# A change to a kernel

A Trainium2 kernel in raw Bass. Each change is traced through the code before it is run; then its result is given, and at the end why.

## The inputs

From the reference program:

~~~python
D_MODEL = 2048
BATCH = 1
SEQ = 256
DEPTH = 1
DEC_BATCH = 1
DEC_SEQ = 64
PAST_LEN = 256
CHUNK = 64
Q_BLOCK = 128
ATT_HEADS = 8
ATT_HD = 64
ATT_WIDTH = ATT_HEADS * 2 * ATT_HD
ROPE_DIM = ATT_HD // 4
ROPE_THETA = 500000.0
SSM_WIDTH = D_MODEL - ATT_WIDTH
SSM_P = 16
SSM_GROUPS = SSM_WIDTH // SSM_P
SSM_N = 64
DT_MIN = 0.001
DT_MAX = 0.1
IN_WIDTH = 3 * ATT_WIDTH + SSM_WIDTH
PEER_HEADS = 8
PEER_KEYS = 128
PEER_EXPERTS = PEER_KEYS * PEER_KEYS
PEER_QDIM = 256
PEER_HALF = PEER_QDIM // 2
PEER_TOPK = 16
PEER_BLOCK = 128
EPS = 1e-6
NEG_INF = -1e30
kernel_name = 'hymba_diffattn_s5_peer_stream_step'
~~~

The reference program's inputs, by name, type and shape:

~~~text
x_prompt: float32 [1, 256, 2048]
x_sample: float32 [1, 64, 2048]
cache_k: float32 [1, 1, 256, 8, 2, 64]
cache_v: float32 [1, 1, 256, 8, 128]
state_ssm_re: float32 [1, 1, 64, 64]
state_ssm_im: float32 [1, 1, 64, 64]
norm1_g: float32 [1, 2048]
w_in: float32 [1, 2048, 4096]
q_norm_g: float32 [1, 64]
k_norm_g: float32 [1, 64]
lambda_q1: float32 [1, 64]
lambda_k1: float32 [1, 64]
lambda_q2: float32 [1, 64]
lambda_k2: float32 [1, 64]
subln_g: float32 [1, 128]
ssm_a_re: float32 [1, 64, 64]
ssm_a_im: float32 [1, 64, 64]
ssm_log_dt: float32 [1, 64]
ssm_b_re: float32 [1, 64, 64, 16]
ssm_b_im: float32 [1, 64, 64, 16]
ssm_c_re: float32 [1, 64, 16, 64]
ssm_c_im: float32 [1, 64, 16, 64]
ssm_d: float32 [1, 1024]
w_glu: float32 [1, 1024, 1024]
b_glu: float32 [1, 1024]
w_out: float32 [1, 2048, 2048]
norm2_g: float32 [1, 2048]
w_peer_q: float32 [1, 2048, 2048]
peer_keys: float32 [1, 8, 2, 128, 128]
peer_u: float32 [1, 16384, 2048]
peer_v: float32 [1, 16384, 2048]
~~~

## The kernel

This version passes the check below. Parts that the changes do not touch are left out, as marked.

~~~python
import math
import numpy as np
import concourse.bass as bass
from concourse import mybir
from contextlib import ExitStack
F32 = mybir.dt.float32
F32R = mybir.dt.float32r
BF16 = mybir.dt.bfloat16
U32 = mybir.dt.uint32
I32 = mybir.dt.int32
ALU = mybir.AluOpType
ACT = mybir.ActivationFunctionType
AX = mybir.AxisListType
P = 128
D = 2048
T_PROMPT, T_SAMPLE = 256, 64
# ... lines 17 to 19 left out
DC = D // P
COLS = 512
# ... lines 22 to 24 left out
SSM_P, GROUPS, SSM_N = 16, 64, 64
GP = GROUPS // 2
STEP = 8
CH_PROMPT, CH_SAMPLE = T_PROMPT // STEP, T_SAMPLE // STEP
CH = CH_PROMPT + CH_SAMPLE
SEG = CH_SAMPLE
SEGS = CH // SEG
# ... lines 32 to 36 left out
SECS = [48, 48, 32]
SECTIONS = len(SECS)
SEC_AT = [sum(SECS[:s]) for s in range(SECTIONS)]
# ... lines 40 to 42 left out
TP = T_PROMPT
GTB = TP // GT
PICKS = PH * TOPK
PICKED = PICKS // 2
# ... lines 47 to 49 left out
B_IN, B_GLU = 0, N_IN
B_OS = B_GLU + N_GLU
# ... lines 52 to 58 stand in the diff
def gate_batches(block):
    blocks, total = GATE_LAST - GATE_FIRST + 1, TP // 4
    return [m for m in range(total) if GATE_FIRST + m * blocks // total == block]
def gather_at(section, product, k):
    if product == "v":
        slot = (k, SECS[0] + SECS[1] + k, 0)[section] if section == 0 else (None, k, SECS[1] + SECS[2] + k)[section]
    else:
        slot = (None, SECS[0] + k, SECS[1] + k)[section]
# ... lines 67 to 70 left out
def build(nc, io):
    ctx = ExitStack()
    def sb(name, shape, dt=F32):
        return ctx.enter_context(nc.sbuf_tensor(name, shape, dt))
    def sem(name):
        return ctx.enter_context(nc.semaphore(name))
    with ctx:
        ring = sb("ring", [P, SLOTS, BLOCK])
        ident = sb("ident", [P, P])
# ... lines 80 to 82 left out
        w_parts = sb("w_parts", [P, 4, 2, 512], F32R)
        with ExitStack() as front:
            small = front.enter_context(nc.sbuf_tensor("small", [P, 1024], F32))
        h_parts = sb("h_parts", [P, 2, 2, TP], F32R)
        psum = ctx.enter_context(nc.psum_tensor("psum", [P, 8, COLS], F32))
# ... lines 88 to 94 left out
        def at(word, *dims):
            n = math.prod(dims)
            assert word + n <= 29392, (word, dims)
            r = experts[:, word:word + n]
            if len(dims) == 2:
                return r.rearrange("p (a b) -> p a b", a=dims[0])
            if len(dims) == 3:
                return r.rearrange("p (a b c) -> p a b c", a=dims[0], b=dims[1])
            return r
# ... lines 104 to 131 left out
        prm = at(22080, 3, GP)
        sm_ = [at(22176 + 32 * i, GP) for i in range(11)]
        smi = at(22176 + 32 * 11, GP)
# ... lines 135 to 137 left out
        uT, u_half = at(0, 8, T), at(14848, 4, 64)
        UG = at(2560, GROUPS, CH)
# ... lines 140 to 155 stand in the diff
        sq_head = at(14336, 1024)
        rt = at(15872, 4, 128)
# ... lines 158 to 191 left out
        acc = ex(16384, DC * TP).rearrange("p (a b) -> p a b", a=DC)
        rows = [ex(20480 + D * i, D) for i in range(3)]
        xs = ex(26624, D)
# ... lines 195 to 202 left out
        def a_block(s):
            return B_EXP + 2 * SEC_AT[s]
        def b_block(s):
            return a_block(s) + SECS[s]
        B_DVE = b_block(0)
        def bank(b, n=COLS):
            return psum[:, b, 0:n]
# ... lines 210 to 216 stand in the diff
            keys qT sc_mm sc_out gmx gex picks pick_tr iota_ps eqa one gs_mm gs_out gw0 gw1 gm0 gm1
            h_g e_w h_hi h_lo e_o e_acc acc_in x_sv y_out xs_tr xs_rows
            xs_sv eid sid xs_in gr0 gr1 gr2 row_used gelu_s sa_in ys ys_out dve""".split()
        S = {n: sem(n) for n in names}
# ... lines 221 to 251 left out
        def score_banks(u):
            return psum[0:TILES[u // HEADS][1], 4:6, 0:T]
        def in_time(ap):
# ... lines 255 to 260 stand in the diff
            four, g4 = (P, 4, STEP, SSM_P), slice(4 * x, 4 * x + 4)
            powers = [spread(w[:, :, g4].rearrange("p j g -> p g j").unsqueeze(3), *four) for w in (AJR, AJI)]
            outs = [spread(w.rearrange("p (g n) -> p g n", g=GP)[:, g4].unsqueeze(2), *four) for w in (bcin[:, 2, :], bcin[:, 3, :], nci)]
            return (*powers, *outs)
        @block.sync
        def _(sp):
# ... lines 267 to 278 left out
            for b in range(SLOTS, N_IN):
# ... lines 280 to 284 left out
                if b == 12:
                    sp.wait_ge(S["u_sv"], 32)
                    for i in range(STEP):
                        sp.dma_start(UG[16 * i:16 * i + 16, :, :],
                                     io["u_tmp"].rearrange("(g n) (i c) -> n i g c", n=SSM_P, c=CH)[:, i]).then_inc(S["ug"], 16)
            for b in range(N_GLU):
                load("w_glu", b, B_GLU + b)
                if b == 1:
                    sp.wait_ge(S["q_ok"], NT)
                    sp.wait_ge(S["k_ok"], NT)
                    for n, (t0, r) in enumerate(TILES):
# ... lines 296 to 301 stand in the diff
                sp.wait_ge(S["in_out"], NT * (4 + c + 1))
                sp.wait_ge(S["in_fold"], 4 + c + 1)
# ... lines 304 to 315 left out
            sp.dma_start(io["x_tmp"], x2T).then_inc(S["x_sv"], 16)
            load("w_pq", SLOTS, B_PQ + SLOTS)
            sp.wait_ge(S["xn2"], DC)
            sp.wait_ge(S["x_sv"], 16)
# ... lines 320 to 339 left out
            for j in range(4):
                sp.wait_ge(S["e_acc"], 8 * (SECTIONS - 1) + 2 * (j + 1))
                sp.dma_start(io["yT"][:, 4 * j:4 * j + 4, :], acc[:, 4 * j:4 * j + 4, :]).then_inc(S["y_out"], 16)
            sp.wait_ge(S["y_out"], 64)
            sp.wait_ge(S["ys_out"], 16)
            sp.wait_ge(S["h_out"], 32)
# ... lines 346 to 348 left out
        def _(pool):
# ... lines 350 to 352 left out
            for j in range(4):
                two = [slice(4 * j + 2 * k, 4 * j + 2 * k + 2) for k in range(2)]
# ... lines 355 to 359 left out
                pool.memset(c_bd[k], 0.0).then_inc(S["cbx"], 1)
            pool.wait_ge(S["wt_tr"], 16)
# ... lines 362 to 372 stand in the diff
                    pool.wait_ge(S["y_mm"], x - 1)
                pool.tensor_tensor(ca_cols(CA[x % 2][1]), rr, ncim, ALU.mult).then_inc(S["cb"], 1)
                pool.tensor_tensor(ca_cols(tmp_ca[1]), ri, cre, ALU.mult).then_inc(S["cb"], 1)
                pool.wait_ge(S["cb"], 3 * x + 2)
                pool.tensor_tensor(CA[x % 2][1], CA[x % 2][1], tmp_ca[1], ALU.subtract).then_inc(S["cb"], 1)
                pool.wait_ge(S["cb"], 3 * x + 3)
            pool.wait_ge(S["ca"], 8)
            pool.wait_ge(S["k_ok"], NT)
            pool.wait_ge(S["y_sv0"], 16 * STEP)
            pool.dma_start(yT[:, 0:4, :], io["y_tmp"].rearrange("(b p) t -> p b t", p=P)[:, 0:4, :]).then_inc(S["y_in0"], 16)
            pool.wait_ge(S["y_sv1"], 16 * STEP)
            pool.dma_start(yT[:, 4:8, :], io["y_tmp"].rearrange("(b p) t -> p b t", p=P)[:, 4:8, :]).then_inc(S["y_in1"], 16)
            pool.wait_ge(S["o_ok"], NT)
            pool.memset(ones2, 1.0).then_inc(S["ones"], 1)
            def low_parts(first, end):
                with pool.Fori(0, (end - first) // SLOTS) as i:
                    for k in range(SLOTS):
                        for q in range(4):
                            pool.wait_ge(S["w_hi"], i * (4 * SLOTS) + (4 * (first + k) + q + 1))
                            pool.tensor_tensor(w_parts[:, q, 1, :], ring[:, k, 512 * q:512 * (q + 1)], w_parts[:, q, 0, :].bitcast(F32),
# ... lines 393 to 403 stand in the diff
                if g >= 3:
                    pool.wait_ge(S["row_used"], g - 2)
# ... lines 406 to 408 left out
        def _(act):
            act.dma_start(g1, io["norm1_g"]).then_inc(S["g1"], 16)
            def high_piece(b, q):
# ... lines 412 to 415 left out
                act.activation(w_parts[:, q, 0, :], ring[:, b % SLOTS, 512 * q:512 * (q + 1)], ACT.Copy).then_inc(S["w_hi"], 1)
            def high(b):
                for q in range(4):
                    high_piece(b, q)
            def x_high(dc):
                if dc % 4 == 0:
                    act.wait_ge(S[f"x{dc // 4}"], 16)
                act.activation(xd[:, dc, 0:T], x_raw[:, dc, :], ACT.Copy, scale=g1[:, dc:dc + 1]).then_inc(S["x_hi1"], 1)
            def project_out(c, n):
                (t0, r), m = TILES[n], NT * c + n
                if c < 4:
                    dst = (q_tok, k_tok)[c // 2][0:r, n, 512 * (c % 2):512 * (c % 2) + 512]
# ... lines 428 to 433 stand in the diff
                    act.activation(dst, psum[64:128, m % 4, :], ACT.Copy, scale=rstd[64:128, 2:3]).then_inc(S["in_out"], 1)
            def state_weights_out(i):
                act.wait_ge(S["wt_tr"], i + 1)
                if i >= 2:
                    act.wait_ge(S["f_mm"], i - 1)
                act.activation(WTs[:, i % 2, :], bank(6 + i % 2), ACT.Copy).then_inc(S["wt"], 1)
            def kernels_out(i):
                j, half = divmod(i, 2)
# ... lines 442 to 448 stand in the diff
                m = NT * kind + n
                act.wait_ge(S["in_out"], NT * (2 * kind + 2))
                act.wait_ge(S["in_fold"], 2 * kind + 2)
# ... lines 452 to 474 stand in the diff
            def y_high(dc):
                act.wait_ge(S[f"y_in{dc // 4}"], 16)
                act.wait_ge(S["w_used"], 4 * 28 + dc + 1)
                act.activation(x_parts[:, 0, dc, :], yT[:, dc, :], ACT.Copy).then_inc(S["y_hi"], 1)
            def heads_T_out(m):
# ... lines 480 to 482 left out
                act.activation(qkT[:, 8 * kind + 4 * j:8 * kind + 4 * j + 4, t0:t0 + r],
                               bank(4 + m % 4).rearrange("p (a b) -> p a b", a=4)[:, :, 0:r], ACT.Copy).then_inc(S["qkT"], 1)
# ... lines 485 to 490 stand in the diff
                                   scale=HD ** -0.5, accum_out=z[0:r, u % 3, c:c + 1]).then_inc(S["s_exp"], 1)
            def weights_T_out(u):
# ... lines 493 to 499 left out
                act.activation(wT[:, u % 2, 0:full, 0:r], src[:, 0:full, 0:r], ACT.Copy).then_inc(S["wT"], 1)
                if kk % P:
                    act.activation(wT[0:64, u % 2, full, 0:r], src[0:64, full, 0:r], ACT.Copy).then_inc(S["wT"], 1)
# ... lines 503 to 512 left out
            def o_high(m):
# ... lines 514 to 517 left out
                act.activation(x_parts[:, 0, 4 * j:4 * j + 4, t0:t0 + r], bank(4 + m % 4).rearrange("p (a b) -> p a b", a=4)[:, :, 0:r],
                               ACT.Copy).then_inc(S["o_hi"], 1)
            def gate_of_y(k):
# ... lines 521 to 523 left out
                act.activation(zb[k % 3], bank((k + 2) % 4, T), ACT.Sigmoid, bias=b_glu[:, k:k + 1]).then_inc(S["glu_s"], 1)
            def s_high(k):
                act.wait_ge(S["s_ok"], k + 1)
                act.wait_ge(S["w_used"], 4 * B_GLU)
                act.activation(in_time(x_parts[:, 0, 8 + k, :]), by_step(zb[k % 3]), ACT.Copy).then_inc(S["s_hi"], 1)
# ... lines 529 to 535 left out
            def x2_rows_out(c):
                act.wait_ge(S["x2_tr"], c + 1)
                act.activation(x2_rows[0:T_SAMPLE, 512 * c:512 * c + 512], psum[0:T_SAMPLE, 5 + c % 2, :], ACT.Copy).then_inc(S["x2_rows"], 1)
# ... lines 539 to 556 left out
            for p in range(16, 4 * B_PQ + 1):
# ... lines 558 to 569 left out
                if p == 28:
                    act.wait_ge(S["lam_e"], 1)
# ... lines 572 to 577 stand in the diff
                    n, late = divmod(p - Q_NORM[kind], 3)
                    if 0 <= n < NT and late == 0:
# ... lines 580 to 582 left out
                for f in range(6):
                    if p == Y_FILLS[f]:
# ... lines 585 to 618 left out
            for dc in range(DC):
                act.wait_ge(S["xn2"], dc + 1)
                act.activation(x_parts[:, 0, dc, :], xn2T[:, dc, :], ACT.Copy).then_inc(S["x2_hi"], 1)
# ... lines 622 to 625 left out
            def queries_out(c):
                act.wait_ge(S["w_used"], 4 * B_PQ + 16 * (c + 1))
                for k in range(4):
                    act.activation(qT[:, 4 * c + k, :], bank(4 * (c % 2) + k, T), ACT.Copy).then_inc(S["qT"], 1)
            def scores_out(c):
                if c == 0:
                    act.wait_ge(S["x2_sv"], 16)
                for n, (t0, r) in enumerate(TILES):
                    act.wait_ge(S["sc_mm"], NT * c + n + 1)
                    act.activation(sc[0:r, n, COLS * c:COLS * (c + 1)], psum[0:r, 4 * (c % 2) + n, :], ACT.Copy).then_inc(S["sc_out"], 1)
# ... lines 636 to 644 left out
            def gelu(s, k):
                act.wait_ge(S["w_used"], 4 * (a_block(s) + k + 1))
                act.activation(H[:, k, :], bank(k % 2, TP), ACT.Gelu_apprx_tanh).then_inc(S["h_g"], 1)
            def hidden_high(s, k):
# ... lines 649 to 652 left out
                act.activation(h_parts[:, k % 2, 0, :], H[:, k, :], ACT.Copy).then_inc(S["h_hi"], 1)
            def gates_out(m):
# ... lines 655 to 659 left out
                act.activation(stage, bank(2 + m % 3).rearrange("p (t i) -> p i t", t=4), ACT.Copy).then_inc(S["gs_out"], 1)
# ... lines 661 to 668 left out
            act.wait_ge(S["x_sv"], 16)
            for s in range(SECTIONS):
                a, b0, n = a_block(s), b_block(s), SECS[s]
                if s:
# ... lines 673 to 678 stand in the diff
                        high_piece(a + b + 1, q)
                        for j, m in enumerate(gates):
# ... lines 681 to 685 left out
                    if s == 0 and 1 <= b <= 4:
                        act.wait_ge(S["xs_tr"], b)
                        act.activation(xs_rows[0:T_SAMPLE, 512 * (b - 1):512 * b], psum[0:T_SAMPLE, 2 + b % 2, :], ACT.Copy).then_inc(S["xs_rows"], 1)
                    if s == 0 and b == 5:
                        act.wait_ge(S["xs_rows"], 4)
                        act.dma_start(io["xs_tmp"], xs_rows[0:T_SAMPLE, :]).then_inc(S["xs_sv"], 16)
# ... lines 692 to 696 left out
                    if s == 0:
# ... lines 698 to 702 left out
                        if b == SAMPLE_IDS:
                            act.wait_ge(S["eid"], 1)
                            act.wait_ge(S["picks"], NT)
                            for half in range(2):
                                to, of = slice(64 * half, 64 * half + 64), slice(PICKED * half, PICKED * (half + 1))
                                act.dma_start(ids[to, :], eid[0:T_SAMPLE, of]).then_inc(S["sid"], 16)
                                act.dma_start(gs_[to, :], gate[0:T_SAMPLE, 2, of]).then_inc(S["sid"], 16)
# ... lines 710 to 728 left out
        def _(dve):
            chain = Chain(dve, "dve")
            def tt(out, a, b, op):
                return dve.tensor_tensor(out, a, b, op)
# ... lines 733 to 745 left out
            mag, half, full = sm_[0], sm_[1], sm_[2]
# ... lines 747 to 765 left out
            def angles():
# ... lines 767 to 773 left out
                dve.tensor_scalar(half, ang, 0.5, None, ALU.mult).then_inc(S["s5dt"], 1)
# ... lines 775 to 818 left out
            def weighted_inputs(w):
                ri, g8 = w % 2, slice(8 * (w // 2), 8 * (w // 2) + 8)
# ... lines 821 to 828 left out
            def output_blocks(k):
                for par in range(2):
                    of = slice(64 * par, 64 * par + 64)
                    chain.add(dve.tensor_copy(c_bd[k][of, :, 16 * par:16 * par + 16], grp((bcin[:, 2, :], nci)[k])[of]))
                chain.wait()
                dve.sem_inc(S["cbx"], 1)
            def norm_factor():
                dve.wait_ge(S["ss1"], 1)
                var_of(rb1[:, 0:T], bank(4, T), D).then_inc(S["rb"], 1)
# ... lines 838 to 841 left out
            def norm_columns():
                dve.wait_ge(S["rtr"], 1)
                dve.tensor_copy(rstd, bank(5, 384).rearrange("p (n k) -> p n k", n=NT)[:, :, 0]).then_inc(S["rst"], 1)
            def inputs_out(c, ks):
# ... lines 846 to 849 left out
                for k in ks:
                    b, dst, half = 4 * c + k, uT[:, 4 * c + k, :].rearrange("p (i c) -> p c i", i=STEP), u_half[:, k, :]
# ... lines 852 to 855 left out
                    tt(dst[:, CH_PROMPT:CH, :], half.rearrange("p (c i) -> p c i", i=STEP),
                       rb1[:, TP:T].rearrange("p (c i) -> p c i", i=STEP), ALU.mult).then_inc(S["u_out"], 1)
            def fold_in(c):
# ... lines 859 to 861 left out
                dve.scalar_tensor_tensor(dst, psum[0:64, m % 4, :], rstd[0:64, 2:3], dst, ALU.mult, ALU.add).then_inc(S["in_fold"], 1)
            def direct_terms():
                tt(k7.rearrange("p (g n) -> p g n", g=GROUPS), spread(skip.unsqueeze(2), P, GROUPS, SSM_P),
                   spread(dmask.unsqueeze(1), P, GROUPS, SSM_P), ALU.mult).then_inc(S["k7o"], 1)
            def own_products(i):
                dve.wait_ge(S["k7mm"], i + 1)
                dve.wait_ge(S["k7o"], 1)
                tt(k7[:, 512 * i:512 * i + 512], bank(4 + i), k7[:, 512 * i:512 * i + 512], ALU.add).then_inc(S["k7o"], 1)
# ... lines 870 to 879 left out
            def state_inputs_out(grp6):
                k = min(6, GP - 6 * grp6)
                dve.wait_ge(S["f_mm"], min(3 * grp6 + 3, 16))
                if grp6 == 0:
                    dve.wait_ge(S["u_sv"], 32)
                dve.tensor_copy(FS.rearrange("p c (r g) -> p r g c", r=2)[:, :, 6 * grp6:6 * grp6 + k, :],
                                bank(4 + grp6 % 2, 480).rearrange("p (r g c) -> p r g c", r=2, c=CH)[:, :, 0:k, :]).then_inc(S["fs"], 1)
            def states_begin():
                dve.wait_ge(S["fs"], 6)
# ... lines 889 to 897 left out
            def state_step(i):
                by = [spread(a.unsqueeze(1), P, SEGS, 2 * GP) for a in (a8r, a8n)]
                carried(HP[:, :, i + 1, :], FS.rearrange("p (s c) x -> p s c x", s=SEGS)[:, :, i, :], HP[:, :, i, :], *by, t1, t2)
            def carry():
                chain(dve.tensor_copy(HP[:, 1, 0, :], HP[:, 0, SEG, :]))
                for g in (1, 2, 3):
                    carried(HP[:, g + 1, 0, :] if g < 3 else HP[:, g, SEG, :], HP[:, g, SEG, :], HP[:, g, 0, :],
                            AR[:, SEG - 1, :], AN[:, SEG - 1, :], t1[:, 0, :], t2[:, 0, :])
                dve.sem_inc(S["hp"], 1)
            def carry_inside(s):
# ... lines 908 to 918 stand in the diff
                chain(tt(ca_cols(tmp_ca[0]), ri, cim, ALU.mult))
                tt(CA[x % 2][0], CA[x % 2][0], tmp_ca[0], ALU.subtract).then_inc(S["ca"], 1)
                dve.wait_ge(S["ca"], x + 1)
# ... lines 922 to 926 left out
            def heads_normed(kind, n):
# ... lines 928 to 931 left out
                if kind == n == 0:
                    dve.wait_ge(S["tm_mm"], 14)
                    dve.wait_ge(S["tz"], 2)
# ... lines 935 to 945 left out
                dve.sem_inc(S[("q_ok", "k_ok")[kind]], 1)
            def y_low(dc):
                dve.wait_ge(S["y_hi"], dc + 1)
                dve.wait_ge(S["w_used"], 121 + dc // 2)
                tt(x_parts[:, 1, dc, :], yT[:, dc, :], x_parts[:, 0, dc, :].bitcast(F32), ALU.subtract).then_inc(S["y_lo"], 1)
            def unseen_keys():
                dve.wait_ge(S["qkT"], 12)
                for n in range(2):
                    dve.memset(psum[0:64, 4:6, KEYS_OF[n] - 64:KEYS_OF[n]], -1.0e30).then_inc(S["zeros"], 1)
# ... lines 955 to 993 left out
            def gated(k):
                dve.wait_ge(S["glu_s"], k + 1)
                tt(zb[k % 3], zb[k % 3], yT[:, k, :], ALU.mult).then_inc(S["s_ok"], 1)
# ... lines 997 to 999 left out
            def residual(t):
# ... lines 1001 to 1003 left out
                for k in range(4):
                    if t >= 4:
                        dve.wait_ge(S["x2_out"], 4 * c + k + 1)
                    tt(x2T[:, 4 * c + k, :], bank((k + 2) % 4, T), x2T[:, 4 * c + k, :], ALU.add).then_inc(S["x2_out"], 1)
            for p in range(4 * B_PQ):
# ... lines 1009 to 1063 left out
                if p == F_AT + 20:
                    states_begin()
                if F_AT + 21 <= p < F_AT + 25:
                    state_step(2 * (p - F_AT - 21))
                    state_step(2 * (p - F_AT - 21) + 1)
                if p == F_AT + 25:
# ... lines 1070 to 1075 stand in the diff
                    if p == (78 + x if x < 2 else 79 + 4 * x):
                        output_powers(x)
# ... lines 1078 to 1080 left out
                for kind in range(2):
                    n, late = divmod(p - Q_NORM[kind], 3)
# ... lines 1083 to 1107 left out
            var_of(rb2, bank(4, T), D).then_inc(S["rb2"], 1)
# ... lines 1109 to 1173 left out
            dve.tensor_copy(psum[:, 7, 0:PK], iota).then_inc(S["iota_ps"], 1)
# ... lines 1175 to 1180 left out
            dve.wait_ge(S["xs_sv"], 16)
# ... lines 1182 to 1198 left out
            def low(b, q):
# ... lines 1200 to 1202 left out
            def weighted(s, k):
# ... lines 1204 to 1208 left out
                dve.wait_ge(S["h_g"], g + 1)
                gate_k = gstream[c % 2].rearrange("p (b i t) -> p b i t", i=GI, t=GT)[:, :, g % GI, :]
                tt(h, h, gate_k, ALU.mult).then_inc(S["e_w"], 1)
            def hidden_low(s, k):
                dve.wait_ge(S["h_hi"], SEC_AT[s] + k + 1)
                tt(h_parts[:, k % 2, 1, :], H[:, k, :], h_parts[:, k % 2, 0, :].bitcast(F32), ALU.subtract).then_inc(S["h_lo"], 1)
# ... lines 1215 to 1222 stand in the diff
                    dve.tensor_scalar(accs, row, coef[:, 0:1], None, ALU.mult).then_inc(S["row_used"], 1)
                else:
                    dve.wait_ge(S["row_used"], g)
                    dve.scalar_tensor_tensor(accs, row, coef[:, k:k + 1], accs, ALU.mult, ALU.add).then_inc(S["row_used"], 1)
            def evacuate(s, p):
                b = (p + 2) % 8
                if p % 2:
                    dve.wait_ge(S["w_used"], 4 * b_block(s) + 4 * SECS[s] - 3 + p // 2)
# ... lines 1231 to 1240 stand in the diff
                    for q in range(3):
                        low(a_block(s) + b, q)
# ... lines 1243 to 1246 left out
                    low(a_block(s) + b, 3)
# ... lines 1248 to 1253 left out
                for k in range(SECS[s]):
                    j = b_block(s) + k
                    low(j, 0)
                    if k + 1 < SECS[s]:
                        weighted(s, k + 1)
                    low(j, 1)
                    hidden_low(s, k)
                    low(j, 2)
# ... lines 1262 to 1267 stand in the diff
                    if s == 2 and k == 25:
                        y, old = rows[0][0:T_SAMPLE, :], rows[1][0:T_SAMPLE, :]
# ... lines 1270 to 1276 left out
        def _(pe):
            def product(out, q, column, moving, start, stop):
                c = slice(column, column + 128)
                pe.matmul(out, w_parts[:, q, 0, c], moving(0), start=start, stop=False)
                pe.matmul(out, w_parts[:, q, 0, c], moving(1), start=False, stop=False)
                return pe.matmul(out, w_parts[:, q, 1, c], moving(0), start=False, stop=stop)
# ... lines 1283 to 1319 left out
            def own_kernels(gp):
# ... lines 1321 to 1323 left out
                if gp % 8 == 0:
                    pe.wait_ge(S["wx"], gp // 4 + 2)
# ... lines 1326 to 1330 left out
            def state_matrices(i):
                if i >= 2:
                    pe.wait_ge(S["wt"], i - 1)
                for k in range(4):
                    ins = pe.transpose(psum[:, 6 + i % 2, 128 * k:128 * k + 128], WX[k % 2][:, 2 * i + k // 2, :], ident[:, :])
                ins.then_inc(S["wt_tr"], 1)
            def state_inputs(i):
                pe.wait_ge(S["wt"], i + 1)
                if i == 0:
                    pe.wait_ge(S["ug"], 16 * STEP)
# ... lines 1341 to 1343 left out
                if i % 3 == 0 and i >= 6:
                    pe.wait_ge(S["fs"], i // 3 - 1)
                for k in range(8):
                    gp, ri, par = 2 * i + k // 4, (k // 2) % 2, k % 2
                    at_w = 128 * (2 * (k // 4) + ri) + 64 * par
                    at_o = 240 * ri + CH * (gp % 6)
                    ins = pe.matmul(psum[64 * par:64 * par + 64, 4 + gp // 6 % 2, at_o:at_o + CH],
                                    WTs[:, i % 2, at_w:at_w + 64], UG[:, 2 * gp + par, :], start=True, stop=True)
                ins.then_inc(S["f_mm"], 1)
            def kernels_moved(i):
                j, half = divmod(i, 2)
                pe.wait_ge(S["k7o"], 3)
                pe.wait_ge(S["wt"], 16)
                if i >= 2:
# ... lines 1358 to 1382 stand in the diff
                r = TILES[n][1]
                pe.wait_ge(S[("q_ok", "k_ok")[kind]], n + 1)
                if m == 0:
                    pe.wait_ge(S["y_gl"], 6)
# ... lines 1387 to 1410 left out
            def scores(u):
# ... lines 1412 to 1419 left out
                for c in range(2):
                    hp = slice(64 * c, 64 * c + 64)
# ... lines 1422 to 1473 left out
            def norm2_sums(k):
# ... lines 1475 to 1478 left out
                pe.matmul(bank(4, T), ones2, sq2[:, k % 4, :], start=k == 0, stop=k == DC - 1).then_inc(S["ss2"], 1)
# ... lines 1480 to 1486 left out
            for p in range(4 * B_PQ):
# ... lines 1488 to 1524 left out
                if F_AT + 2 <= p < F_AT + 18:
                    state_inputs(p - F_AT - 2)
                if F_AT <= p < F_AT + 16:
                    state_matrices(p - F_AT)
# ... lines 1529 to 1536 stand in the diff
                for u in range(NT * HEADS):
# ... lines 1538 to 1553 left out
            def key_scores(c):
# ... lines 1555 to 1557 left out
                for n, (t0, r) in enumerate(TILES):
                    for j in range(4):
                        hc = 4 * c + j
# ... lines 1561 to 1591 left out
            def hidden(s, i, b, waits, gates=()):
                for q in range(4):
# ... lines 1594 to 1597 left out
                    for d in range(4):
                        dc = 4 * q + d
                        if dc == 0 and waits == "acc":
                            pe.wait_ge(S["e_acc"], 8 * (s - 1) + b + 1)
                        if dc == 0 and waits == "gelu":
                            pe.wait_ge(S["h_g"], i * 4 + (SEC_AT[s] + b - 1))
                        ins = product(bank(b % 2, TP), q, 128 * d, lambda p: x_parts[:, p, dc, 0:TP], dc == 0, dc == DC - 1)
                    ins.then_inc(S["w_used"], 1)
                    for j, m in enumerate(gates):
# ... lines 1607 to 1633 stand in the diff
                    for b in range(n):
                        hidden(0, 0, b, "gelu" if b >= 2 else None, gate_batches(b))
# ... lines 1636 to 1651 left out
                    pe.wait_ge(S["gs_out"], TP // 4)
                else:
                    for b in range(SLOTS):
                        hidden(s, 0, b, "gelu" if b >= 2 else "acc")
                    with pe.Fori(1, n // SLOTS) as i:
                        for b in range(SLOTS):
                            hidden(s, i, b, "gelu")
# ... lines 1659 to 1666 stand in the diff
                for k in range(n - SLOTS, n):
                    outputs(s, 0, k, last=k == n - 1)
def stream(w, order=None):
    rows, columns = w.shape
    b = w.reshape(rows // COLS, 4, P, columns // COLS, COLS).transpose(3, 0, 2, 1, 4)
    if order is not None:
        b = np.concatenate([b[c, rows] for c, rows in order])
# ... lines 1674 to 1677 left out
def kernel(**inputs):
# ... lines 1679 to 1716 left out
    io = {k: nc.dram_tensor(f"in_{k}", v.shape, F32, kind="ExternalInput").ap() for k, v in arrays.items()}
    outs = {"yT": (P, DC, TP), "ys": (T_SAMPLE, D), "k_all": (T, 1024), "v_all": (T, 1024), "states": (P, 2, 2 * GP)}
    for k, shape in outs.items():
        io[k] = nc.dram_tensor(f"out_{k}", shape, F32, kind="ExternalOutput").ap()
    for k, shape in (("u_tmp", (1024, T)), ("y_tmp", (1024, T)), ("x_tmp", (P, DC, T)), ("x2_tmp", (T_SAMPLE, D)), ("xs_tmp", (T_SAMPLE, D))):
        io[k] = nc.dram_tensor(k, shape, F32, kind="Internal").ap()
# ... lines 1723 to 1725 left out
    yT, ys, k, v, st = (np.asarray(res[f"out_{n}"]) for n in outs)
# ... lines 1727 to 1731 stand in the diff
~~~

## The check

Each version is built for the chip and then run in the instruction-level simulator with its race detector on. The run must end, and the outputs must be finite and agree with the reference within bounds. A version can fail by a data race, a semaphore race, a deadlock, NaN or inf, wrong values, a read of memory that it has not written, or a refusal by the build. The simulator fills memory that was never written with NaN and refuses most reads of bytes that still belong to an earlier tile.

## Change 1, to the kernel above

~~~diff
--- before.py
+++ after.py
@@ -52,7 +52,7 @@
 B_OO = B_OS + N_OUT // 2
 B_PQ = B_OO + N_OUT // 2
 K7_AT, F_AT, TM_AT, Y_AT, QKT_AT, ATT_AT = 36, 48, 66, 80, 114, 120
-Q_NORM, Y_FILLS, O_NORM, O_TURN = (81, 101), (95, 96, 107, 108, 115, 115), (143, 157, 171), (167, 168, 169, 171, 174, 175)
+Q_NORM, Y_FILLS, O_NORM, O_TURN = (81, 101), (91, 95, 103, 107, 115, 115), (143, 157, 171), (167, 168, 169, 171, 174, 175)
 KEYS_OF = [128, 256, 320]
 B_EXP = B_PQ + N_PQ
 GATE_EXP, GATE_FIRST, GATE_LAST, SAMPLE_EXP, SAMPLE_IDS = 22, 25, 37, 43, 46
@@ -140,16 +140,16 @@
         WTs = at(20480, 2, 512)
         FS = at(0, CH, 2 * GP)
         k7 = at(15360, 1024)
-        HP = at(18432, SEGS * (SEG + 1), 2 * GP).rearrange("p (s c) x -> p s c x", s=SEGS)
+        HP = at(26320, SEGS * (SEG + 1), 2 * GP).rearrange("p (s c) x -> p s c x", s=SEGS)
         t1, t2 = at(22592, SEGS, 64), at(22912, SEGS, 64)
         pw_r, pw_i, pw_t = at(21504, SEG, GP), at(21760, SEG, GP), at(22016, SEG // 2, GP)
         far1, far2 = at(13312, SEG - 1, 64), at(13760, SEG - 1, 64)
         AR, AN = at(14208, SEG, 2 * GP), at(14720, SEG, 2 * GP)
-        HCt = at(0, 2 * GP, CH)
+        HB = [at(0, GP, 2 * CH), at(20480, GP, 2 * CH)]
         Tm = at(5120, GROUPS, 128)
         CA = [[at(18432 + 1024 * i + 512 * k, 4, 128) for k in range(2)] for i in range(2)]
         tmp_ca = [at(13312, 4, 128), at(13824, 4, 128)]
-        Yb = at(20480, GROUPS, CH)
+        Yb = at(10752, GROUPS, CH)
         yT = at(15872, 8, T)
         q_tok, k_tok = at(23248, NT, 1024), at(26320, NT, 1024)
         v_tok = [at(14336, NT, 512), at(0, NT, 512)]
@@ -210,7 +210,7 @@
         names = """consts g1 x0 x1 x2 x3 x_hi1 x_lo1 sq1 ones ss1 rb rbs rbt rtr rst s5in
             slot0 slot1 slot2 slot3 w_hi f_lo w_lo v_lo w_used
             u_out u_sv ug cbx in_out in_fold lam_e lam s5dt s5exp s5sin wx cbd k7mm k7o tm_mm tm tz
-            wt_tr wt f_mm fs hp hc h_out ca cb y_mm y_gl y_sv0 y_sv1 y_in0 y_in1
+            wt_tr wt f_mm fs hp hin hc hci hz h_out ca cb y_mm y_gl y_sv0 y_sv1 y_in0 y_in1
             qsq hvar hstd q_ok k_ok qk_tr qkT v_out k_out cache zeros
             s_mm s_mx s_exp w_ready w_tr wT pv o_out ovar ostd o_ok o_tr o_hi o_lo
             y_hi y_lo glu_s s_ok s_hi s_lo x_re x2_out sq2 ss2 rb2 std2 x2_tr x2_rows x2_sv xn2 x2_hi x2_lo
@@ -255,6 +255,12 @@
             return ap.rearrange("p (c j) -> p j c", j=STEP)
         def by_step(ap):
             return ap.rearrange("p (j c) -> p j c", j=STEP)
+        def kernel_at(g):
+            return (g + GROUPS // 2) % GROUPS
+        def states_of(ri, par):
+            of = slice(64 * par, 64 * par + 64)
+            return (HB[ri][of, :, CH * par:CH * par + CH].rearrange("p x (s c) -> p x s c", s=SEGS),
+                    HP[of, :, 0:SEG, GP * ri:GP * ri + GP].rearrange("p s c x -> p x s c"))
         def ca_cols(ap):
             return ap.rearrange("p g (j n) -> p g j n", j=STEP)
         def ca_parts(x):
@@ -296,6 +302,8 @@
                         sp.dma_start(io["k_all"][t0:t0 + r, :], k_tok[0:r, n, :]).then_inc(S["k_out"], 16)
             sp.wait_ge(S["y_mm"], 8)
             sp.dma_start(ckT, io["cache_k"]).then_inc(S["cache"], 16)
+            sp.wait_ge(S["y_sv0"], 16 * STEP)
+            sp.wait_ge(S["y_sv1"], 16 * STEP)
             for b in range(2):
                 sp.dma_start(cv[:, b, :], io["cache_v"][b * P:(b + 1) * P, :]).then_inc(S["cache"], 16)
             for c in range(2):
@@ -362,11 +370,20 @@
             pool.memset(Tm, 0.0).then_inc(S["tz"], 1)
             pool.wait_ge(S["tz"], 1)
             pool.wait_ge(S["k7o"], 3)
-            pool.tensor_copy(Tm[:, :, P - SSM_P:], k7.rearrange("p (g n) -> p g n", g=GROUPS)).then_inc(S["tz"], 1)
+            for half in range(2):
+                pool.tensor_copy(Tm[:, kernel_at(32 * half):kernel_at(32 * half) + 32, P - SSM_P:],
+                                 k7[:, 512 * half:512 * half + 512].rearrange("p (g n) -> p g n", g=GP)).then_inc(S["tz"], 1)
             pool.wait_ge(S["hp"], 1)
+            pool.wait_ge(S["tz"], 3)
+            for ri in range(2):
+                for par in range(2):
+                    if ri or par:
+                        pool.wait_ge(S["hz"], 2 * ri + par)
+                    pool.memset(HB[ri][64 * par:64 * par + 64, :, CH * (1 - par):CH * (1 - par) + CH], 0.0).then_inc(S["hz"], 1)
             pool.dma_start(io["states"][:, 0, :], HP[:, SEGS - 2, SEG, :]).then_inc(S["h_out"], 16)
             pool.dma_start(io["states"][:, 1, :], HP[:, SEGS - 1, SEG, :]).then_inc(S["h_out"], 16)
-            pool.wait_ge(S["hc"], 1)
+            pool.wait_ge(S["hz"], 4)
+            pool.wait_ge(S["hc"], 2)
             for x in range(8):
                 rr, ri, cre, cim, ncim = ca_parts(x)
                 if x >= 2:
@@ -393,11 +410,6 @@
                                                ALU.subtract).then_inc(S["w_lo"], 1)
             low_parts(B_PQ, B_DVE)
             pool.wait_ge(S["sid"], 64)
-            pool.wait_ge(S["x_sv"], 16)
-            pool.dma_start(acc, io["x_tmp"][:, :, 0:TP]).then_inc(S["acc_in"], 16)
-            pool.wait_ge(S["xs_sv"], 16)
-            for half in range(2):
-                pool.dma_start(xs[64 * half:64 * half + 64, :], io["xs_tmp"]).then_inc(S["xs_in"], 16)
             pool.wait_ge(S["gs_mm"], TP // 4)
             for g in range(2 * PICKED):
                 b, k = g % 3, g % PICKED
@@ -428,6 +440,9 @@
                 else:
                     dst = v_tok[c - 4][0:r, n, :]
                 act.wait_ge(S["w_used"], 4 * (8 + 4 * c + 4))
+                if c == 2 and n == 0:
+                    act.wait_ge(S["hc"], 2)
+                    act.wait_ge(S["h_out"], 32)
                 if n < 2:
                     act.activation(dst, bank(m % 4), ACT.Copy, scale=rstd[:, n:n + 1]).then_inc(S["in_out"], 1)
                 else:
@@ -442,7 +457,7 @@
                 n = SSM_P * (j + 1)
                 act.wait_ge(S["tm_mm"], i + 1)
                 act.wait_ge(S["tz"], 1)
-                act.activation(Tm[0:n, 32 * half:32 * half + 32, 16 * j:16 * j + 16], psum[0:n, 6 + half, :].rearrange("p (g n) -> p g n", g=GP),
+                act.activation(Tm[0:n, kernel_at(32 * half):kernel_at(32 * half) + 32, 16 * j:16 * j + 16], psum[0:n, 6 + half, :].rearrange("p (g n) -> p g n", g=GP),
                                ACT.Copy).then_inc(S["tm"], 1)
             def squares(kind, n):
                 r = TILES[n][1]
@@ -452,23 +467,19 @@
                 if m:
                     act.wait_ge(S["hvar"], m)
                 else:
-                    act.wait_ge(S["hc"], 1)
+                    act.wait_ge(S["hc"], 2)
                 act.activation(sq_head[0:r, :], (q_tok, k_tok)[kind][0:r, n, :], ACT.Square).then_inc(S["qsq"], 1)
             def head_std(m):
                 r = TILES[m % NT][1]
                 act.wait_ge(S["hvar"], m + 1)
                 act.activation(hv[0:r, :], hv[0:r, :], ACT.Sqrt).then_inc(S["hstd"], 1)
             def y_out(f):
-                trio, par = divmod(f, 2)
-                k = min(12, GP - 12 * trio)
-                act.wait_ge(S["y_mm"], min(3 * trio + 3, 8))
-                if f == 0:
-                    act.wait_ge(S["h_out"], 32)
-                act.activation(Yb.rearrange("p (a b) c -> p b a c", b=2)[:, par, 12 * trio:12 * trio + k, :],
-                               bank(4 + f % 4, CH * k).rearrange("p (g c) -> p g c", g=k),
+                k = min(6, GP - 6 * f)
+                act.wait_ge(S["y_mm"], -(-(6 * f + k) // 4))
+                act.activation(Yb[:, 12 * f:12 * f + 2 * k, :], bank(4 + f % 4, 2 * CH * k).rearrange("p (g c) -> p g c", g=2 * k),
                                ACT.Gelu_apprx_tanh).then_inc(S["y_gl"], 1)
             def y_save(half):
-                act.wait_ge(S["y_gl"], 4 + 2 * half)
+                act.wait_ge(S["y_gl"], 3 + 3 * half)
                 for j in range(STEP):
                     act.dma_start(io["y_tmp"].rearrange("(g n) (j c) -> n j g c", n=SSM_P, c=CH)[:, j, 32 * half:32 * half + 32],
                                   Yb[16 * j:16 * j + 16, 32 * half:32 * half + 32, :]).then_inc(S[f"y_sv{half}"], 16)
@@ -485,6 +496,9 @@
             def exponentials(u):
                 n = u // HEADS
                 act.wait_ge(S["s_mx"], u + 1)
+                if u == 0:
+                    act.wait_ge(S["y_sv0"], 16 * STEP)
+                    act.wait_ge(S["y_sv1"], 16 * STEP)
                 r, kk = TILES[n][1], KEYS_OF[n]
                 for c in range(2):
                     act.activation(sm[u % 3][0:r, c, 0:kk], score_banks(u)[:, c, 0:kk], ACT.Exp, bias=nb[0:r, u % 3, c:c + 1],
@@ -572,6 +586,10 @@
                     act.activation(lam2, lam2, ACT.Exp).then_inc(S["lam"], 1)
                 if 0 <= p - F_AT - 3 < 16:
                     state_weights_out(p - F_AT - 3)
+                if p == F_AT + 30:
+                    for par in range(2):
+                        act.wait_ge(S["hin"], 1)
+                        act.activation(*states_of(1, par), ACT.Copy).then_inc(S["hci"], 1)
                 if 0 <= p - TM_AT - 4 < 14:
                     kernels_out(p - TM_AT - 4)
                 for kind in range(2):
@@ -673,6 +691,12 @@
                     act.wait_ge(S["h_lo"], SEC_AT[s])
                 for b in range(n):
                     if b == n - 1:
+                        if s == 0:
+                            act.wait_ge(S["sid"], 64)
+                            act.wait_ge(S["xs_sv"], 16)
+                            act.dma_start(acc, io["x_tmp"][:, :, 0:TP]).then_inc(S["acc_in"], 16)
+                            for half in range(2):
+                                act.dma_start(xs[64 * half:64 * half + 64, :], io["xs_tmp"]).then_inc(S["xs_in"], 16)
                         hidden_high(s, 0)
                     gates = gate_batches(b) if s == 0 else []
                     for q in range(4):
@@ -908,11 +932,11 @@
                 inner = (P, SEG - 1, 2 * GP)
                 carried(HP[:, s, 1:SEG, :], HP[:, s, 1:SEG, :], spread(HP[:, s, 0:1, :], *inner), AR[:, 0:SEG - 1, :], AN[:, 0:SEG - 1, :], far1, far2)
             def states_turned():
-                dve.tensor_copy(HCt.rearrange("p x (s c) -> p x s c", s=SEGS),
-                                HP[:, :, 0:SEG, :].rearrange("p s c x -> p x s c")).then_inc(S["hc"], 1)
+                for par in range(2):
+                    dve.tensor_copy(*states_of(0, par)).then_inc(S["hc"], 1)
             def output_powers(x):
                 rr, ri, cre, cim, ncim = ca_parts(x)
-                dve.wait_ge(S["hc"], 1)
+                dve.wait_ge(S["hc"], 2)
                 if x >= 2:
                     dve.wait_ge(S["y_mm"], x - 1)
                 chain.add(tt(ca_cols(CA[x % 2][0]), rr, cre, ALU.mult))
@@ -1070,6 +1094,8 @@
                     carry()
                 if p in (F_AT + 26, F_AT + 27, F_AT + 28):
                     carry_inside(p - F_AT - 25)
+                if p == F_AT + 28:
+                    dve.sem_inc(S["hin"], 1)
                 if p == F_AT + 29:
                     states_turned()
                 for x in range(8):
@@ -1215,8 +1241,6 @@
             def gathered(g):
                 row, k = rows[g % 3], g % PICKED
                 dve.wait_ge(S[f"gr{g % 3}"], 16 * (g // 3 + 1))
-                if g == 0:
-                    dve.wait_ge(S["xs_in"], 32)
                 if g < PICKED:
                     dve.scalar_tensor_tensor(row, row, 1.0, xs, ALU.mult, ALU.mult, accum_out=dots[:, k:k + 1]).then_inc(S["row_used"], 1)
                 elif k == 0:
@@ -1231,10 +1255,9 @@
                 else:
                     dve.wait_ge(S["e_o"], 4 * s + p // 2 + 1)
                 a = acc[:, 2 * p:2 * p + 2, :].rearrange("p a b -> p (a b)")
-                if s == 0:
-                    dve.tensor_copy(a, bank(b)).then_inc(S["e_acc"], 1)
-                else:
-                    tt(a, bank(b), a, ALU.add).then_inc(S["e_acc"], 1)
+                if s == p == 0:
+                    dve.wait_ge(S["acc_in"], 16)
+                tt(a, bank(b), a, ALU.add).then_inc(S["e_acc"], 1)
             weighted(0, 0)
             for s in range(SECTIONS):
                 for b in range(SECS[s] if s else 0):
@@ -1262,6 +1285,8 @@
                     for g in gather_at(s, "v", k):
                         gathered(g)
                     low(j, 3)
+                    if s == 0 and k == 1:
+                        dve.wait_ge(S["xs_in"], 32)
                     if s == 1 and k == 4:
                         dve.wait_ge(S["gelu_s"], 1)
                         chain(tt(coef, coef, gs_, ALU.mult))
@@ -1358,25 +1383,26 @@
                     pe.wait_ge(S["tm"], i - 1)
                 n = SSM_P * (j + 1)
                 pe.matmul(psum[0:n, 6 + half, :], ident[:, P - n:P], k7[:, 512 * half:512 * half + 512], start=True, stop=True).then_inc(S["tm_mm"], 1)
-            def group_outputs(g):
-                x, par, gp = g // 8, g % 2, g // 2
-                fill = 2 * (gp // 12) + par
-                if g == 0:
+            def pair_outputs(gp):
+                x, fill = gp // 4, gp // 6
+                if gp == 0:
                     pe.wait_ge(S["tm"], 14)
-                    pe.wait_ge(S["tz"], 2)
+                    pe.wait_ge(S["tz"], 3)
                     pe.wait_ge(S["fs"], 6)
-                    pe.wait_ge(S["hc"], 1)
-                if g % 8 == 0:
+                    pe.wait_ge(S["hz"], 4)
+                    pe.wait_ge(S["hc"], 2)
+                    pe.wait_ge(S["hci"], 2)
+                if gp % 4 == 0:
                     pe.wait_ge(S["ca"], x + 1)
                     pe.wait_ge(S["cb"], 3 * x + 3)
-                if gp % 12 == 0 and fill >= 4:
+                if gp % 6 == 0 and fill >= 4:
                     pe.wait_ge(S["y_gl"], fill - 3)
-                pr = slice(64 * par, 64 * par + 64)
-                out = psum[:, 4 + fill % 4, CH * (gp % 12):CH * (gp % 12) + CH]
-                pe.matmul(out, Tm[:, g, :], UG[:, g, :], start=True, stop=False)
-                pe.matmul(out, CA[x % 2][0][pr, gp % 4, :], HCt[pr, gp, :], start=False, stop=False)
-                ins = pe.matmul(out, CA[x % 2][1][pr, gp % 4, :], HCt[pr, GP + gp, :], start=False, stop=True)
-                if g % 8 == 7:
+                out = psum[:, 4 + fill % 4, 2 * CH * (gp % 6):2 * CH * (gp % 6) + 2 * CH]
+                for par in range(2):
+                    pe.matmul(out[:, CH * par:CH * par + CH], Tm[:, kernel_at(2 * gp + par), :], UG[:, 2 * gp + par, :], start=par == 0, stop=False)
+                pe.matmul(out, CA[x % 2][0][:, gp % 4, :], HB[0][:, gp, :], start=False, stop=False)
+                ins = pe.matmul(out, CA[x % 2][1][:, gp % 4, :], HB[1][:, gp, :], start=False, stop=True)
+                if gp % 4 == 3:
                     ins.then_inc(S["y_mm"], 1)
             def heads_T(m):
                 n, kind, j = m // 4, m // 2 % 2, m % 2
@@ -1529,8 +1555,7 @@
                 if TM_AT <= p < TM_AT + 14:
                     kernels_moved(p - TM_AT)
                 if Y_AT <= p < Y_AT + 32:
-                    group_outputs(2 * (p - Y_AT))
-                    group_outputs(2 * (p - Y_AT) + 1)
+                    pair_outputs(p - Y_AT)
                 if QKT_AT <= p < QKT_AT + 6:
                     heads_T(2 * (p - QKT_AT))
                     heads_T(2 * (p - QKT_AT) + 1)
@@ -1607,27 +1632,21 @@
                         if 4 * j // len(gates) == q:
                             spread_gates(m)
             def outputs(s, i, k, first=False, last=False):
+                n = SECS[s]
                 pe.wait_ge(S["h_lo"], i * 4 + (SEC_AT[s] + k + 1))
                 for q in range(4):
                     pe.wait_ge(S["v_lo"], i * 16 + (4 * (b_block(s) + k - B_DVE) + q + 1))
-                    for n in range(2):
-                        if first and q == 3:
-                            pe.wait_ge(S["h_g"], SEC_AT[s] + SECS[s] - 1 + n)
-                        out = bank((2 * q + n + 2) % 8)
-                        high, low = (h_parts[:, k % 2, p, 128 * n:128 * n + 128] for p in range(2))
-                        pe.matmul(out, high, w_parts[:, q, 0, :], start=first, stop=False)
-                        pe.matmul(out, high, w_parts[:, q, 1, :], start=False, stop=False)
-                        ins = pe.matmul(out, low, w_parts[:, q, 0, :], start=False, stop=last)
-                        if last and n == 0:
+                    for d in range(4):
+                        dd = 4 * q + d
+                        if first and dd == 12:
+                            pe.wait_ge(S["h_g"], SEC_AT[s] + n - 1)
+                        if first and dd == 14:
+                            pe.wait_ge(S["h_g"], SEC_AT[s] + n)
+                        out = psum[:, (dd // 2 + 2) % 8, TP * (dd % 2):TP * (dd % 2 + 1)]
+                        ins = product(out, q, 128 * d, lambda p: h_parts[:, k % 2, p, :], first and dd % 2 == 0, last and dd % 2 == 1)
+                        if last and d == 1:
                             ins.then_inc(S["e_o"], 1)
                     ins.then_inc(S["w_used"], 1)
-            def residual_rows():
-                pe.wait_ge(S["acc_in"], 16)
-                for q in range(4):
-                    for n in range(2):
-                        for d in range(4):
-                            pe.matmul(psum[:, (2 * q + n + 2) % 8, 128 * d:128 * d + 128], acc[:, 4 * q + d, 128 * n:128 * n + 128],
-                                      ident[:, :], start=False, stop=False)
             for s in range(SECTIONS):
                 n = SECS[s]
                 if s == 0:
@@ -1659,8 +1678,6 @@
                     pe.wait_ge(S["e_acc"], 8 * s)
                 for k in range(SLOTS):
                     outputs(s, 0, k, first=k == 0)
-                if s == 0:
-                    residual_rows()
                 with pe.Fori(1, n // SLOTS - 1) as i:
                     for k in range(SLOTS):
                         outputs(s, i, k)
@@ -1727,5 +1744,5 @@
     st = st.reshape(2, SSM_N, 2, 2, GP).transpose(2, 3, 4, 0, 1).reshape(2, 2, 1, 1, GROUPS, SSM_N)
     kp, ks = (k[s].reshape(1, 1, -1, HEADS, 2, HD) for s in (slice(0, T_PROMPT), slice(T_PROMPT, T)))
     vp, vs = (v[s].reshape(1, 1, -1, HEADS, 2 * HD) for s in (slice(0, T_PROMPT), slice(T_PROMPT, T)))
-    y = np.ascontiguousarray(yT.reshape(P, 4, 2, COLS).transpose(2, 0, 1, 3).reshape(T_PROMPT, D))
+    y = np.ascontiguousarray(yT.transpose(2, 1, 0).reshape(T_PROMPT, D))
     return (y[None], ys[None], kp, vp, st[0, 0], st[0, 1], ks, vs, st[1, 0], st[1, 1])
~~~

### Trace

1. Hunks in order.
- `Y_FILLS` becomes (91, 95, 103, 107, 115, 115).
- `HP` moves to word 26320, `HCt` becomes `HB[0]` at 0 and `HB[1]` at 20480, and `Yb` moves to 10752.
- Semaphores `hin`, `hci` and `hz` are new, as are the helpers `kernel_at` and `states_of`.
- SP waits on `y_sv0/1` before loading `cv`.
- Pool copies k7 in two halves, adds four memsets of `HB`, and loses the `acc` and `xs` loads.
- ACT gains waits at `c == 2`, the permuted `Tm`, new `y_out` and `y_save`, a wait before the exponentials, the imaginary state copy, and the `acc`/`xs` DMAs at b = 47.
- DVE: `hc` now reaches 2, `hin` is raised, the `xs_in` wait moves, and `evacuate` always adds.
- PE gets `pair_outputs` and transposed `outputs`; `residual_rows` goes. The host turns y.

2. Layout. SEG = 8, SEGS = 5, CH = 40. `HP` has 45*64 = 2880 words, 26320..29200, inside the 29392 bound and over `k_tok` (26320..29392). `project_out` c = 2 is the first `k_tok` write. It waits `hc` 2, `h_out` 32 and `w_used` 80, and PE raises `w_used` 80 only behind ACT's `w_hi` 80, which follows ACT's own `HP` read at p = 78. Any earlier occupants of 26320 would be in left-out lines.

3. `HB[1]` is 20480..23040, over `WTs`, `pw_*`, `prm`, `sm_`, `t1` and part of `t2`. Pool clears it after `hp` 1, which DVE raises after `carry`, the last printed user of `t1` and `t2`. `WTs` was read for `f_mm` 16, which precedes `fs` 6. `carry_inside` uses `far1, far2`, outside the range. The old `Yb` held the same words while `ca_parts` was still in use, so those operands lie elsewhere. `HB[0]` is over `FS`, last read by `state_step` at p = 72. This closes.

4. Are all bytes of `HB` written? For par 0, rows 0:64 get states in columns 0:40 and zeros in 40:80; par 1 mirrors that. PE waits `hz` 4, `hc` 2 and `hci` 2. ACT's copy waits `hin`, raised at p = 76 after `carry_inside(3)`. No NaN enters the 128-row contraction.

5. `Yb` 10752..13312 lies over `Tm` slots 44..63, which under `kernel_at` hold groups 12..31.
- f = 0 writes to word 11232, slots 44..47, groups 12..15; it waits ceil(6/4) = 2, so groups 0..15 are done.
- f = 1 reaches slot 51, group 19; `y_mm` 3 covers groups to 23.
- f = 2 reaches group 23 with `y_mm` 5; f = 3 reaches group 26 with 6; f = 4 and 5 wait 8.

The overlay is safe. `y_save(0)` needs groups 0..31, and three fills give 36.

6. PSUM in `pair_outputs`. Six pairs take 480 columns. The Trainium skill's PSUM page says `first_mm` clears bits over the bank and not data, and a later matmul without it overwrites clear bits. Par 0 starts, par 1 then overwrites its own 40 columns, and both CA products add. Finished pairs keep their data. Fill 4 (gp 24) waits `y_gl` 1 and fill 5 waits 2.

7. Deadlock? Y fills: `y_mm` 2 comes at PE step 87 against ACT 91, 3 at 91 against 95, 5 at 99 against 103, 6 at 103 against 107, and 8 at 111 against 115. `project_out(2, 0)` waits `h_out`, which needs only `hp`, `tz` 3 and Pool's own memsets. No cycle is seen.

8. `tz` now ends at 3, yet `heads_normed` still has `dve.wait_ge(S["tz"], 2)`. Value 2 covers only the first k7 half. The second half is 15872..16384, exactly `rt`. Is DVE's `rt` write ordered by another path? ACT's `project_out(2, 0)` waits `h_out` 32, issued by Pool after `tz` 3. If it precedes ACT's `squares(0, 0)` at p = 81, `qsq`/`hstd` carries the order. The call line is left out, so this remains weak but probably covered.

9. Expert outputs. dd = 4q+d goes to bank (dd//2+2)%8, columns 256*(dd%2). The even half starts and the odd half overwrites cleared bits. dd = 12 is bank 0 and waits for all but one gelu; dd = 14 is bank 1 and waits for all. `e_o` after d = 1 marks p = 2q, and `w_used` marks p = 2q+1. With `acc` as [P, 16, 256], slice 2p:2p+2 matches, and the host transpose gives t, dc*128+p. Values agree.

10. Who orders the `acc` load with its first use? The load is `act.dma_start(acc, io["x_tmp"]...)` with `acc_in`. PE's wait on `acc_in` left with `residual_rows`. The only printed wait now is `if s == p == 0: dve.wait_ge(S["acc_in"], 16)`, before evacuating p = 0. Is p = 0 the first evacuated? PE's `hidden` for s >= 1 writes `bank(b % 2)` after `e_acc >= 8*(s-1)+b+1`. So with s = 1, b = 0 it writes bank 0 after one evacuation, and with b = 1 bank 1 after two. Bank 0 belongs to p = 6 and bank 1 to p = 7. The passing kernel can allow those writes only if DVE evacuates 6 and 7 first; with p = 0 first, bank 2 would be freed while bank 0 was overwritten. The call lines are left out, but this wait fixes their order.

11. Then `evacuate(0, 6)` runs `tt(a, bank(b), a, ALU.add)` on `acc[:, 12:14]` with no `acc_in` wait, and p = 7 likewise; the wait comes only with the third. Before the change s = 0 was a plain copy, and PE waited for `acc_in` after the first four outputs blocks. Does another chain cover it? DVE waits `xs_in` 32 at k = 1, and those DMAs follow the `acc` DMA on ACT's queue. The Trainium skill's DMA page says completion is not FIFO per issuing engine, so `xs_in` may not cover `acc`. `e_o` 4 comes from PE, which waits on neither. The DMA write and the DVE read and write of those words are likely unordered.

12. The `xs_in` wait sits after k = 1's gathers. Slots for g = 0 depend on left-out lines of `gather_at`; the same shape at s = 1, k = 4 suggests that gathers start later. Pool's dropped `xs_sv` wait before `rows` rests on `sid`, which follows `eid` on DVE; where `eid` is set is left out.

13. Weighing: arithmetic, overlays and fills hold. The strongest fault is the unwaited `acc` access by `evacuate(0, 6)`, inferred from PE's `e_acc` counts; the stale `tz` 2 is a second possible race, met earlier if its cover is missing. In time the DMA would long be done, so values would be right and only the race detector would object. The forecast is a data race, with doubt because the evacuation calls are unseen.

Verdict before the run: it fails with a data race (chance of passing: 42 in 100).

### Result

The version passed the check. It also gave the right result on a Trainium2 chip.

## Why change 1 passed

A near version failed with a data race:

~~~text
RaceCondition: Serialization hazard (Pool instruction with Q7 core 0 writing SBUF partitions 64-79 then Pool instruction with Q7 core 4 writing SBUF partitions 64-79): the earlier instruction is Pool instruction #30 and engine Pool is only synchronized with Pool instructions through #29 when the current instruction issues; two Q7 cores both reading, or both writing, the same 16 SBUF partitions at the same time can corrupt data and hang the Pool engine (seen on trn2 hardware). Make the Pool engine wait for the earlier instruction's completion before it issues the current one.
Earlier instruction:
[cut]
~~~

From that version to this one:

~~~diff
--- before.py
+++ after.py
@@ -383,4 +383,5 @@
             pool.dma_start(io["states"][:, 0, :], HP[:, SEGS - 2, SEG, :]).then_inc(S["h_out"], 16)
             pool.dma_start(io["states"][:, 1, :], HP[:, SEGS - 1, SEG, :]).then_inc(S["h_out"], 16)
+            pool.wait_ge(S["hz"], 4)
             pool.wait_ge(S["hc"], 2)
             for x in range(8):
@@ -1399,5 +1400,5 @@
                 out = psum[:, 4 + fill % 4, 2 * CH * (gp % 6):2 * CH * (gp % 6) + 2 * CH]
                 for par in range(2):
-                    pe.matmul(out[:, CH * par:CH * par + CH], Tm[:, kernel_at(2 * gp + par), :], UG[:, 2 * gp + par, :], start=True, stop=False)
+                    pe.matmul(out[:, CH * par:CH * par + CH], Tm[:, kernel_at(2 * gp + par), :], UG[:, 2 * gp + par, :], start=par == 0, stop=False)
                 pe.matmul(out, CA[x % 2][0][:, gp % 4, :], HB[0][:, gp, :], start=False, stop=False)
                 ins = pe.matmul(out, CA[x % 2][1][:, gp % 4, :], HB[1][:, gp, :], start=False, stop=True)
~~~

The tightest place is Pool's handover from the `HB` memsets to its own `CA` arithmetic. The memsets with `par` = 1 start at partition 64, so by the settled Q7 count core 0 writes partitions 64-79. The following `pool.tensor_tensor(ca_cols(CA[x % 2][1]), rr, ncim, ALU.mult)` spans 128 partitions from 0, so core 4 writes 64-79. The words differ; the message's rule concerns two cores on the same 16 partitions, and asks Pool to wait for the earlier instruction's completion.

Inside the loop, `pool.wait_ge(S["hz"], 2 * ri + par)` waits for 1, 2 and 3 before the second, third and fourth memset. Nothing there waits for the fourth. This version adds `pool.wait_ge(S["hz"], 4)` before the `x` loop. The near version lacks it, and its message names cores 0 and 4 on partitions 64-79, with Pool synchronized only through #29 when #30 is the earlier instruction. The rest of the message is cut, but the waits up to 3 cover the first three memsets, and the only Pool line that differs is the wait for the fourth, so #30 is the fourth memset. The other line that differs, `start=par == 0`, is on PE and cannot order Pool; it concerns the values, as step 6 explains.

`pool.wait_ge(S["hc"], 2)` is no substitute, since DVE raises `hc` without having waited for `hz`. PE's wait for `hz` 4 does not hold Pool. The Trainium skill's GPSIMD page also says that consecutive Pool instructions are no barrier between Q7 cores.

The trace in hindsight. Step 11 carried the wrong verdict: its race was not there. From `pe.wait_ge(S["e_acc"], 8 * (s - 1) + b + 1)` step 10 said the passing kernel could work only if p = 6 and 7 were evacuated first. The evacuation calls are left out of the print, and the trace tested no other ordering between DVE and PE. SP saves `acc[:, 4 * j:4 * j + 4, :]` after `8 * (SECTIONS - 1) + 2 * (j + 1)`, which fits ascending p in the last section. Step 11 built an unordered access on the inferred order; the race detector reported none. The pass fits step 10's order, p = 6 and 7 first: `hidden` writes bank 0 after one evacuation of the section and bank 1 after two.

No step visited Pool's own sequence. Steps 3 and 4 treated the memsets as overlay and coverage, and step 7 only as a possible deadlock. The loop's waits stop at 3, and `64 * par` shifts the cores; both are printed.

Step 8's second suspected race, at `tz` 2, was not reported either; the passing version still has that wait.

To carry over. When a change adds Pool instructions that start at a partition other than 0, recount the Q7 cores for each one and its Pool neighbours, and find Pool's own wait for the last of them before the next Pool instruction on those partitions.
